# A change to a kernel

A Trainium2 kernel in Tile. Each change is traced through the code before it is run; then its result is given, and at the end why.

## The inputs

From the reference program:

~~~python
D_MODEL = 1024
BATCH = 1
SEQ = 512
DEPTH = 1
N_HEADS = 8
HEAD_DIM = 128
ATTN_WIDTH = N_HEADS * HEAD_DIM
ROPE_THETA = 10000.0
IDX_HEADS = 8
IDX_DIM = 64
IDX_TOPK_MAX = 256
Q_BLOCK = 32
SGU_GROUPS = 8
SGU_WIDTH = 1024
SGU_GROUP_DIM = SGU_WIDTH // SGU_GROUPS
CHUNK = 128
N_GROUPS = 4
EXPERTS_PER_GROUP = 8
N_EXPERTS = N_GROUPS * EXPERTS_PER_GROUP
TOP_K_INNER = 2
D_EXPERT = 256
NORM_EPS = 1e-6
SPLIT_SIZES = (ATTN_WIDTH, ATTN_WIDTH, ATTN_WIDTH,
               IDX_HEADS * IDX_DIM, IDX_DIM, IDX_HEADS,
               SGU_WIDTH, SGU_WIDTH,
               D_MODEL, D_MODEL)
D_IN_PROJ = sum(SPLIT_SIZES)
N_META = 16
BLOCK = 128
LEAD_PAD = BLOCK - N_META
SB_HEAD_DIM = 64
SB_WIDTH = D_MODEL // 2
SB_HEADS = SB_WIDTH // SB_HEAD_DIM
HG_HEAD_DIM = 128
HG_WIDTH = D_MODEL - SB_WIDTH
HG_HEADS = HG_WIDTH // HG_HEAD_DIM
MIX_WIDTH = SB_WIDTH + HG_WIDTH
IN_SPLITS = [SB_WIDTH, SB_WIDTH, SB_WIDTH, HG_WIDTH, HG_WIDTH, HG_WIDTH, HG_WIDTH]
EPS = 1e-6
def setup_inputs(seed=0):
    out = dict(first_inputs(seed))
    for name, value in second_inputs(seed + 1).items():
        if name != "x":
            out[name + "_2"] = value
    return out
def setup_inputs(seed=0):
    import zlib
    import numpy as np
    out = dict(_drawn_inputs(seed))
    spreads = {}
    factors = {'sgu_norm_g': 3.725,
     'b_router_group': 2.747,
     'sb_gain_2': 10.021,
     'hg_gain_2': 17.275,
     'b_router_group_2': 14.6,
     'b_router_expert_2': 24.56,
     'g_final_2': 7.452,
     'b_router_expert': 6.842,
     'g_ffn_2': 5.787}
    for name, (base, spread) in spreads.items():
        noise = np.random.default_rng([zlib.crc32(name.encode()), seed]).standard_normal(out[name].shape)
        drawn = base * np.exp(spread * noise) if base else spread * noise
        out[name] = __import__('jax').numpy.asarray(drawn.astype(out[name].dtype))
    for name, factor in factors.items():
        out[name] = (out[name] * factor).astype(out[name].dtype)
    return out
~~~

## The kernel

This version passes the check below. Parts that the changes do not touch are left out, as marked.

~~~python
import itertools
from contextlib import ExitStack
import numpy as np
import concourse.bass as bass
import concourse.tile as tile
from concourse import mybir
from concourse._compat import with_exitstack
F32 = mybir.dt.float32
F32R = mybir.dt.float32r
BF16 = mybir.dt.bfloat16
I32 = mybir.dt.int32
U32 = mybir.dt.uint32
# ... lines 13 to 17 left out
T = 512
D = 1024
NT = T // 128
KD = D // 128
# ... lines 22 to 39 left out
def after(K, x, y):
    K.tc.add_manual_dep(x.ins, y.ins.name, mybir.DependencyInfo(mybir.DependencyClass.NoSync,
                                                                mybir.DependencyReason.DATA), reason="order")
def position_gap(K, pool, behind=None):
# ... lines 44 to 49 left out
def rsqrt(K, pool, a, n, name, keep=None):
# ... lines 51 to 54 left out
    nc.vector.tensor_scalar(sh, a.bitcast(I32), 1, None, op0=ALU.logical_shift_right)
# ... lines 56 to 82 left out
    def __init__(self, K, pool, nr=4, nb=3):
        self.K, self.pool, self.nr, self.nb = K, pool, nr, nb
# ... lines 85 to 116 left out
    def tile(self, shape, dt, name, tag=None, bufs=None):
        return self.pool.tile(shape, dt, name=name, tag=self.tag, bufs=self.n)
# ... lines 119 to 131 left out
def proj_col(K, W, acc_pool, src, c0, xh, xl, evac, nb=4):
# ... lines 133 to 144 left out
def proj_tok2(K, W, acc_pool, src, c0, xh, xl, evac, extra=None):
# ... lines 146 to 160 left out
def proj_col2(K, W, acc_pool, src, c0, xh, xl, evac, ws=()):
# ... lines 162 to 174 left out
    K.nc.scalar.activation(junk, x, AF.Square, accum_out=out)
def transpose_split(K, work, psp, x_of, r, gainT, hi, lo, name, nps=4, tag="ps"):
    nc = K.nc
    dg = work.tile([128, NT, 128], F32, name=name + "dg")
# ... lines 179 to 181 left out
        ps = psp.tile([128, NT, 128], F32, name=f"{name}p{k}", tag=tag, bufs=nps)
# ... lines 183 to 191 left out
    pss = [psp.tile([128, NT, 128], F32, name=f"{name}p{k}") for k in range(KD)]
# ... lines 193 to 202 left out
    ps = psp.tile([128, NT, 128], F32, name=name + "al")
    for t in range(NT):
        dg = work.tile([128, 512], F32, name=f"{name}dg{t}", tag="rpa", bufs=2)[:, 0:128]
# ... lines 206 to 236 left out
    K.cos = pool.tile([128, NT, 64], F32, name="cos")
    K.sin = pool.tile([128, NT, 64], F32, name="sin")
    K.nsin = pool.tile([128, NT, 64], F32, name="nsin")
    nc.scalar.activation(K.sin, rs, AF.Sin)
    nc.scalar.activation(K.cos, rc, AF.Sin)
def rope(K, work, src, t, heads, half, name, out=None):
# ... lines 243 to 247 left out
    s4 = src.rearrange("p (h two d) -> p h two d", two=2, d=half)
# ... lines 249 to 269 left out
        self.tiles, self.n, self.i = tiles, n, 0
# ... lines 271 to 273 left out
        per = self.n // len(self.tiles)
# ... lines 275 to 277 left out
        self.of, self.i = tile_, 0
    def tile(self, shape, dt, **kw):
        c = self.i % self.of.shape[1]
        self.i += 1
        return self.of[:, c:c + 1].bitcast(dt)
def dense1(K, tc, A, later=None, router=None, dump=None):
# ... lines 284 to 288 left out
    def P(name, stack=st, **kw):
        return stack.enter_context(tc.tile_pool(name=name, bufs=1, reuse_waits="tile", **kw))
    with st:
        cst = P("d1c")
        wp = P("d1w")
        small = st.enter_context(tc.tile_pool(name="d1s", bufs=2, reuse_waits="tile"))
# ... lines 295 to 303 left out
        with tc.tile_pool(name="d1x0", bufs=1, side="right", reuse_waits="tile") as x0:
# ... lines 305 to 312 left out
            with tc.tile_pool(name="d1tp", bufs=1, space=PSUM, reuse_waits="tile") as tp:
# ... lines 314 to 370 left out
                ps = psp.tile([128, 512], F32, name=f"sp{i}_{h}", tag="ps")
# ... lines 372 to 384 left out
                m8 = work.tile([128, 8], F32, name=f"m8_{i}_{q}", tag="m8", bufs=2)
# ... lines 386 to 430 left out
                nm = small.tile([128, 1], F32, name=f"nm{u}", tag="nm", bufs=4)
# ... lines 432 to 494 left out
        with tc.tile_pool(name="d1y", bufs=1, reuse_waits="tile") as yp_:
# ... lines 496 to 507 left out
                ps = psp.tile([128, 4, 128], F32, name=f"mx{gg}", tag="ps")
# ... lines 509 to 558 left out
        rows, junk = block("rows"), block("junk")
        K.table = nc.scalar.preload_act_table_set("natural_log_exp_and_others")
# ... lines 561 to 579 left out
CAP = 64
NE = 32
NPAIR = NE // 2
NOV = 16
OVER_AT = 3
URGENT = 500
FAR = 65536.0
def iota(K, pool, name, n, step, base, chan=0, behind=None):
# ... lines 588 to 595 left out
    K.tri = pool.tile([128, 128], BF16, name="tri")
    nc.vector.tensor_scalar(K.tri, jp, 0.0, None, op0=ALU.is_gt)
    K.ones = pool.tile([128, 128], BF16, name="onesb")
    nc.vector.memset(K.ones, 1.0)
    K.w4 = iota(K, pool, "w4", 4, -1, 8, behind=behind)
    K.i32 = iota(K, pool, "i32", 32, 1, 0, behind=behind)
ROWS = 2 * T
NOWHERE = 2.0 * ROWS
# ... lines 604 to 609 left out
    K.i256 = iota(K, pool, "i256", 256, 1, 0)
    K.e64 = iota(K, pool, "e64", 32, CAP, 0)
    K.sid = iota(K, pool, "sid", 32, 128, 0, 1)
    K.s0 = iota(K, pool, "s0", 32, 128, 0)
    K.back = iota(K, pool, "back", 2 * NT, 128, -int(NOWHERE), 1)
# ... lines 615 to 617 left out
def load_router(K, A, tiles, behind=None):
# ... lines 619 to 625 left out
    for h in range(2):
        rows = slice(h * 512, (h + 1) * 512)
# ... lines 628 to 632 left out
class Chosen:
    def __init__(self, pool):
        self.lg = pool.tile([128, NT, 36], F32, name="lg")
        self.rr = pool.tile([128, NT], F32, name="rr")
        self.gm = pool.tile([128, NT], F32, name="gm")
        self.m8 = pool.tile([128, NT, 8], F32, name="m8")
        self.idx = pool.tile([128, NT, 2], F32, name="idx")
        self.rank = pool.tile([128, NT, 2], F32, name="rank")
        self.slot = pool.tile([128, NT, 2], F32, name="slot")
        self.ohs = pool.tile([128, NT, NE], BF16, name="ohs")
class RouterFront:
    def __init__(self, K, keep, routers, small, work, sfx, bank, rows, junk):
        self.K, self.bank, self.rows, self.junk, self.small, self.sfx = K, bank, rows, junk, small, sfx
        self.gT, self.wr, self.br = routers
        self.keep, self.work = keep, work
        self.at = {}
    def turn(self, t):
        K, nc = self.K, self.K.nc
        hs = K.h[:, t, :]
# ... lines 652 to 675 left out
        self.at[t] = sq, mTs
    def logits(self, t):
        K, nc = self.K, self.K.nc
# ... lines 679 to 683 left out
        nc.scalar.activation(y, y, AF.Exp, scale=-0.5)
# ... lines 685 to 687 left out
        ps = self.bank(f"mlg{t}" + self.sfx)
# ... lines 689 to 693 left out
    def choose(self, t):
        K, nc, keep, V = self.K, self.K.nc, self.keep, self.K.nc.vector
        L, w = keep.lg[:, t, :], self.work(f"mw{t}" + self.sfx)
        gm, m8 = keep.gm[:, t:t + 1], keep.m8[:, t, :]
        gw, bg, gn = w[:, 0:4], w[:, 4:8], w[:, 8:9]
        el, ix, oh = w[:, 16:48], w[:, 48:56].bitcast(U32), [w[:, 56:88], w[:, 88:120]]
        V.tensor_reduce(gm, L[:, 0:4], axis=mybir.AxisListType.X, op=ALU.max)
        V.scalar_tensor_tensor(gw, L[:, 0:4], gm, K.w4, op0=ALU.is_equal, op1=ALU.mult)
        V.tensor_reduce(gn, gw, axis=mybir.AxisListType.X, op=ALU.max)
# ... lines 703 to 709 left out
        V.tensor_scalar(oh[0], K.i32, i0, None, op0=ALU.is_equal)
        V.scalar_tensor_tensor(keep.ohs[:, t, :], K.i32, i1, oh[0], op0=ALU.is_equal, op1=ALU.add)
        V.tensor_scalar(oh[1], K.i32, i1, None, op0=ALU.is_equal)
        self.at[t] = oh, w[:, 120:124]
    def place(self, t):
        K, nc, keep, V = self.K, self.K.nc, self.keep, self.K.nc.vector
        oh, w = self.at.pop(t)
        ps = self.bank(f"mrk{t}" + self.sfx)[:, 0:NE]
        for u in range(t):
            nc.tensor.matmul(ps, K.ones, keep.ohs[:, u, :], start=(u == 0), stop=False)
        K.ranked = nc.tensor.matmul(ps, K.tri, keep.ohs[:, t, :], start=(t == 0), stop=True)
# ... lines 721 to 729 left out
class Ring:
    def __init__(self, K, pools, name):
        self.K, self.pools, self.name, self.i, self.last = K, pools, name, 0, None
# ... lines 733 to 737 left out
    def fill(self, dst, src):
        d = self.K.nc.sync.dma_start(dst, src)
        if self.last is not None:
            after(self.K, d, self.last)
# ... lines 742 to 746 left out
def moe(K, tc, A, sfx, F, first, second, nleft, nring, nlast, order, whole=(), meanwhile=None, out=None):
    nc = K.nc
    st = ExitStack()
    NF = F // 128
    turns = 1 if nlast else 2
    with st:
        P = lambda name, stack=st, **kw: stack.enter_context(tc.tile_pool(name=name + sfx, bufs=1, reuse_waits="tile", **kw))
        rp = P("mring", side="right")
        rp2 = P("mring2", side="right")
        xc = P("mxn")
        lp = P("mringl")
# ... lines 758 to 764 stand in the diff
        py_ = P("mpy", space=PSUM)
        def bank(name, tag):
            return (pg if tag in ("g", "tp") else py_).tile([128, 512], F32, name=name, tag=tag, bufs=2)
        ring = Ring(K, [lp] * nleft + [rp] * (nring - nleft - nlast) + [rp2] * nlast, "rg" + sfx)
        def firsts(p):
            return [(e, nm, hf, A[nm][0, e, hf * 512:(hf + 1) * 512, :].rearrange("(p k) n -> p k n", k=4), [128, 4, 512])
                    for nm in first for hf in range(2) for e in (2 * p, 2 * p + 1)]
        def seconds(p):
# ... lines 773 to 787 stand in the diff
            while nxt[0] < len(jobs) and ring.i < nring + n + (n >= spare):
                if late and nxt[0] == len(jobs) - 2:
                    break
                e, nm, hf, src, shape = jobs[nxt[0]]
                nxt[0] += 1
                wt[e, nm, hf] = ring.load(src, shape)
            if late and nxt[0] == len(jobs) - 2 and ring.i + 1 < nring + n + (n >= spare):
                nxt[0] += 2
                places = [ring.place(j[4]) for j in jobs[-2:]]
                for q in range(2):
                    for (e, nm, hf, src, shape), t in zip(jobs[-2:], places):
                        wt[e, nm, hf] = t
                        c = slice(q * 512, q * 512 + 512)
                        ring.fill(t[:, :, c], src[:, :, c])
# ... lines 802 to 807 stand in the diff
        mi = cst.tile([1, 64], I32, name="mi" + sfx)
        sfr = cst.tile([128, 2, T], U16, name="sfr" + sfx)
        ohs0 = [xn.tile([128, 2, 256], F32R, name="oh0" + sfx)]
        ohs0.append(xt.tile([128, 2, 256], F32R, name="oh1" + sfx, **(dict(tag="xT", bufs=3) if nlast else {})))
        xnh, xnl = {}, {}
        for t in (NT - 1, *range(NT - 1)):
            xnh[t], xnl[t] = ((xc if t > 1 else xn).tile([128, 2, 4, 128], F32R, name=f"xn{i}{t}" + sfx, tag=f"xn{i}{t}",
                                                          bufs=1) for i in "hl")
        def one_hot(ohs, t, s0, s1, n):
            oh = ohs[t // 2][:, t % 2, 0:n]
# ... lines 818 to 834 stand in the diff
                if n == 128:
                    xT = both[:, 4 * h:4 * h + 4, :]
                else:
                    xT = xt.tile([128, 4, n], F32, name=f"xT{h}" + name, tag="xT", bufs=3)
                res.append(xT)
                for k2 in range(2):
                    ps = bank(f"xp{h}{k2}" + name, "tp").rearrange("p (a b) -> p a b", a=2)[:, :, 0:n]
                    for k in range(2):
                        for t in range(NT):
                            nc.tensor.matmul(ps[:, k, :], xnh[t][:, h, 2 * k2 + k, :], oh[t], start=(t == 0),
                                             stop=False)
                            nc.tensor.matmul(ps[:, k, :], xnl[t][:, h, 2 * k2 + k, :], oh[t], start=False,
                                             stop=(t == NT - 1))
                    kk = h * 4 + k2 * 2
                    nc.vector.tensor_tensor(xT[:, k2 * 2:k2 * 2 + 2, :], ps,
                                            gT[:, kk:kk + 2, None].to_broadcast([128, 2, n]), op=ALU.mult)
            return res
        def first_dispatch():
            pss = {(h, k2): bank(f"xp{h}{k2}0" + sfx, ("g", "tp")[h]).rearrange("p (a b) -> p a b", a=2)
                   for h in range(2) for k2 in range(2)}
            for t in range(NT):
                oh = one_hot(ohs0, t, keep.slot[:, t, 0:1], keep.slot[:, t, 1:2], 256)
                for h in range(2):
                    hc = columns(K, t, h)
                    for kk in range(4):
                        ps = pss[h, kk // 2][:, kk % 2, :]
                        first = t == 0 and kk % 2 == 0
# ... lines 862 to 864 left out
                        else:
                            m = nc.tensor.matmul(ps, xnh[t][:, h, kk, :], oh, start=first, stop=False,
                                                 skip_group_check=True)
                            nc.tensor.matmul(ps, xnl[t][:, h, kk, :], oh, start=False, stop=(t == NT - 1),
                                             skip_group_check=True)
                        after(K, m, getattr(K, order[t][h]))
            res = []
            for h in range(2):
                xT = xt.tile([128, 4, 256], F32, name=f"xT{h}0" + sfx, tag="xT", bufs=3)
                res.append(xT)
                for kk in range(2):
                    nc.scalar.activation(xT[:, kk, :], pss[h, 0][:, kk, :], AF.Copy, scale=gT[:, h * 4 + kk:h * 4 + kk + 1])
                nc.vector.tensor_tensor(xT[:, 2:4, :], pss[h, 1],
                                        gT[:, h * 4 + 2:h * 4 + 4, None].to_broadcast([128, 2, 256]), op=ALU.mult)
            return res
        keep = A["front"]
        rr = keep.rr
        for t in (NT - 1, *range(NT - 1)):
            for h in range(2):
                nc.scalar.activation(xnh[t][:, h], columns(K, t, h), AF.Copy)
# ... lines 885 to 985 stand in the diff
            return aT
        def gu(pss):
# ... lines 988 to 1003 stand in the diff
                if q == 0:
                    K.rows_high, K.rows_low = hi, lo
                ys.append((yh, yl))
            return C, ys
        def send(py, gate, rows, name):
            y = wk.tile([128, D], F32, name="ys" + name, tag="y", bufs=2)
            nc.scalar.activation(y[:, 0:512], py[0], AF.Copy, scale=gate)
            nc.vector.tensor_scalar(y[:, 512:D], py[1], gate, None, op0=ALU.mult)
            nc.gpsimd.indirect_dma_start(yd, bass.IndirectOffsetOnAxis(ap=rows, axis=0), y, None,
                                         bounds_check=ROWS - 1, oob_is_err=False)
        def come_back():
            for k in range(2):
# ... lines 1016 to 1034 stand in the diff
            def whole(self, t, tag):
                self.pss[t] = [bank(f"f{t}{q}", tag) for q in range(2)]
                for q in range(2):
                    nc.tensor.matmul(self.pss[t][q], K.ident, K.h[:, t, q * 512:(q + 1) * 512], start=True, stop=False)
            def split(self, t, hi, lo):
                nc.scalar.activation(hi, K.h[:, t, :], AF.Copy)
                nc.vector.tensor_tensor(lo, K.h[:, t, :], f32(hi), op=ALU.subtract)
                self.parts[t] = hi, lo
            def halves(self, t, tag, identr):
                self.pss[t] = [bank(f"f{t}{q}", tag) for q in range(2)]
                for q in range(2):
                    for i, x in enumerate(self.parts[t]):
                        nc.tensor.matmul(self.pss[t][q], identr, x[:, q * 512:(q + 1) * 512], start=(i == 0), stop=False)
            def add(self, t, C, ys, qs=range(2), stop=False):
                for q in qs:
                    for y in ys[q]:
                        nc.tensor.matmul(self.pss[t][q], C[:, t * 128:(t + 1) * 128], y, start=False,
                                         stop=(stop and y is ys[q][1]))
        def finish(sums, identr, C, ys):
# ... lines 1054 to 1072 left out
            def result(t):
# ... lines 1074 to 1076 left out
                act(y, y, AF.Exp, scale=-0.5)
# ... lines 1078 to 1080 left out
                for q in range(2):
                    c = slice(q * 512, (q + 1) * 512)
                    o = os[t // 2][:, t % 2, c]
                    nc.vector.scalar_tensor_tensor(o, sums.pss[t][q], r, gf[:, c], op0=ALU.mult, op1=ALU.mult)
                    nc.sync.dma_start(out[0, t * 128:(t + 1) * 128, c], o)
            for t, q in ((0, 0), (1, 0), (0, 1), (1, 1)):
                square(t, q)
            result(0)
            square(2, 0)
            square(2, 1)
            result(1)
            square(3, 0)
# ... lines 1093 to 1103 stand in the diff
                    with tc.For_i(0, n_over, 1) as j:
                        e = nc.values_load(mi[0:1, bass.ds(j, 1)], engines=[mybir.EngineType.SP], min_val=0,
                                           max_val=NE - 1,
                                           skip_runtime_bounds_check_because="it was held below the number of experts")
                        b3 = ov.tile([128, 3], F32, name="ob3")
                        for i, src in enumerate((K.s0, gsl[:, 0, :], gsl[:, 1, :])):
# ... lines 1110 to 1116 stand in the diff
                            pss.append(ps)
                            for hf in range(2):
                                nc.sync.dma_start(w1, A[nm][0, bass.ds(e, 1), hf * 512:(hf + 1) * 512, :]
                                                  .rearrange("o (p k) n -> p (o k) n", k=4))
# ... lines 1121 to 1127 stand in the diff
                                              .rearrange("o (p k) n -> p (o k) n", k=2))
                            for k in range(2):
                                f = hf * 2 + k
                                for q in range(2):
# ... lines 1132 to 1153 stand in the diff
            todo = [(q, f, s) for q in range(2) for f in range(NF) for s in range(2)]
# ... lines 1155 to 1192 stand in the diff
            sums = Sums()
            sums.whole(0, "c")
            hi, lo = ([ring.place([128, 2, D], F32R) for i in range(2)] for j in range(2))
            identr = wk1.tile([128, 128], F32R, name="identr", tag="sg", bufs=turns)
            nc.scalar.activation(identr, K.ident, AF.Copy)
            for t in (1, 2):
                sums.split(t, hi[t // 2][:, t % 2, :], lo[t // 2][:, t % 2, :])
            fetch(per - 4 * len(first))
            sums.halves(1, "tp", identr)
            C, ys = gated(second_products(late[0], aTs[late[0]]), *places(late[0]))
            t = NT - 1
            for q in range(2):
                ps = bank(f"c{q}{t}l", "g")
                for i, y in enumerate(ys[q]):
                    nc.tensor.matmul(ps, C[:, t * 128:(t + 1) * 128], y, start=(i == 0), stop=(i == 1))
                hs = K.h[:, t, q * 512:(q + 1) * 512]
# ... lines 1209 to 1219 left out
TM = T + NM
def mask_tiles(K, pool):
    K.uneg, K.umeta = (pool.tile([128, 128], F32R, name=n) for n in ("uneg", "umeta"))
    K.oneg = pool.tile([128, 128], F32, name="oneg")
    K.heads = pool.tile([128, 2], F32, name="heads")
    K.lev = [pool.tile([128, 128], mybir.dt.uint8, name=f"lv{i}") for i in range(7)]
# ... lines 1226 to 1239 left out
def dense2_masks(K, temp):
# ... lines 1241 to 1261 left out
    nc.vector.tensor_scalar(real, real, float(NM), None, op0=ALU.is_lt)
# ... lines 1263 to 1266 left out
    nc.vector.scalar_tensor_tensor(um, xf, 32.0, f32(K.uneg), op0=ALU.is_lt, op1=ALU.mult)
# ... lines 1268 to 1275 left out
    for lg in range(7):
        B = float(1 << lg)
# ... lines 1278 to 1280 left out
        nc.vector.scalar_tensor_tensor(K.lev[lg], xf, B, hi, op0=ALU.is_ge, op1=ALU.mult)
# ... lines 1282 to 1292 left out
def dense2(K, tc, A, router, dump=None):
# ... lines 1294 to 1298 left out
    def P(name, stack=st, **kw):
        return stack.enter_context(tc.tile_pool(name=name, bufs=1, reuse_waits="tile", **kw))
    with st:
        cst = P("d2c")
        small = st.enter_context(tc.tile_pool(name="d2s", bufs=2, reuse_waits="tile"))
# ... lines 1304 to 1324 left out
        def bank(name, tag="ps"):
            return (psz if tag == "z" else psp).tile([128, 512], F32, name=name, tag=tag, bufs=BANKS[tag])
        gm, gfm, gain, lbl = (K.vecs[:, 8 * i:8 * i + 8] for i in range(4))
# ... lines 1328 to 1340 left out
        with tc.tile_pool(name="d2x0", bufs=1, side="right", reuse_waits="tile") as x0:
# ... lines 1342 to 1345 left out
            for k in range(KD):
# ... lines 1347 to 1350 left out
                lo = nc.vector.scalar_tensor_tensor(rl_[:, k, :], ps, gfm[:, k:k + 1], f32(rx[:, k, :]), op0=ALU.mult,
# ... lines 1352 to 1375 left out
                dg = x0.tile([128, 128], F32, name=f"n2dg{t}", tag="dg", bufs=2)
# ... lines 1377 to 1426 left out
        first = hp.tile([128, T], F32, name="first")
# ... lines 1428 to 1433 left out
        def levels(h):
            lf = hp.tile([128, TM], F32, name=f"lf{h}", tag="lf", bufs=1)
# ... lines 1436 to 1446 left out
            for lg in range(7):
                B = 1 << lg
                nb = T // (2 * B)
                v4 = lambda ap: ap.rearrange("p (n two b) -> p n two b", two=2, b=B)
                x = hp.tile([128, T], F32, name=f"x{h}{lg}", tag="X", bufs=3)
# ... lines 1452 to 1463 left out
            qe = hp.tile([128, T], F32, name=f"qe{h}", tag="X", bufs=3)
# ... lines 1465 to 1507 left out
            sq = hp.tile([128, T], F32, name=f"hsq{h}", tag="X", bufs=3)
# ... lines 1509 to 1756 left out
def block_pair_kernel(ctx: ExitStack, tc: tile.TileContext, A: dict, out: bass.AP):
    nc = tc.nc
    K = Ctx()
    K.nc, K.tc = nc, tc
    g = ctx.enter_context(tc.tile_pool(name="glob", bufs=1, reuse_waits="tile"))
    gd = ctx.enter_context(tc.tile_pool(name="gdram", bufs=1, space=DRAM))
    K.h = g.tile([128, NT, D], F32, name="hres")
    K.hd = gd.tile([T, D], F32, name="hd")
    K.yd = [gd.tile([ROWS, D], F32, name=f"yd{i}") for i in range(2)]
# ... lines 1766 to 1769 left out
    for i, s in ((1, ""), (2, "_2")):
        B = dict(A)
# ... lines 1772 to 1782 left out
    K.vecs = g.tile([128, 36], F32, name="vecs")
    K.ident = g.tile([128, 128], F32, name="ident")
    K.onef = g.tile([128, 128], F32, name="onef")
# ... lines 1786 to 1793 left out
    mask_tiles(K, masks.enter_context(tc.tile_pool(name="masks", bufs=1, reuse_waits="tile")))
# ... lines 1795 to 1826 left out
~~~

## The check

Each version is built for the chip and then run in the instruction-level simulator with its race detector on. The run must end, and the outputs must be finite and agree with the reference within bounds. A version can fail by a data race, a semaphore race, a deadlock, NaN or inf, wrong values, a read of memory that it has not written, or a refusal by the build. The simulator fills memory that was never written with NaN and refuses most reads of bytes that still belong to an earlier tile. Tile gives a tile its slot at its first write; tiles of one tag take their slots in the order in which the code first writes them, while other ready work may be reordered; a deadlock over slots is found when the kernel is built.

## Change 1, to the kernel above

~~~diff
--- before.py
+++ after.py
@@ -758,7 +758,7 @@
         xt = P("mx")
         cst = P("mc")
         wk1 = P("mw1") if nlast else None
-        P("mgap").tile([128, 152 if nlast else 88], F32, name="gap" + sfx)
+        P("mgap").tile([128, 80 if nlast else 16], F32, name="gap" + sfx)
         xn = P("mn")
         small = st.enter_context(tc.tile_pool(name="ms" + sfx, bufs=2, reuse_waits="tile"))
         pg = P("mpg", space=PSUM)
@@ -773,15 +773,15 @@
             return [(e, second, hf, A[second][0, e, hf * 256:(hf + 1) * 256, :].rearrange("(p k) n -> p k n", k=2),
                      [128, 2, 1024]) for hf in range(NF // 2) for e in (2 * p, 2 * p + 1)]
         late = list(range(NPAIR - 2, NPAIR)) if out is not None else []
-        jobs = []
+        jobs = firsts(0)
         for p in range(NPAIR):
-            jobs += firsts(p) + (seconds(p) if p not in late else [])
+            jobs += (firsts(p + 1) if p + 1 < NPAIR else []) + (seconds(p) if p not in late else [])
         for p in late:
             jobs += seconds(p)
         wt = {}
         used, nxt = [0], [0]
         per = 4 * len(first) + NF
-        spare = nring + OVER_AT * per + 4 * len(first) - 1 if nlast else len(jobs)
+        spare = nring + (OVER_AT + 1) * 4 * len(first) + OVER_AT * NF - 1 if nlast else 2 * len(jobs)
         def fetch(done, less=0):
             used[0] += done
             n = used[0] - less
@@ -802,6 +802,9 @@
         fetch(0)
         gT, wr, br = A["routers"]
         sf = cst.tile([128, 2, NT], F32, name="sf" + sfx)
+        gates = cst.tile([128, 2, NT], F32, name="gates" + sfx)
+        nb = cst.tile([128, NE], F32, name="nb" + sfx)
+        inc = cst.tile([128, NE], F32, name="inc" + sfx)
         gsl = cst.tile([128, 2, 32], F32, name="gsl" + sfx)
         to = cst.tile([128, 32], I32, name="to" + sfx)
         yd = K.yd[int(sfx) - 1]
@@ -818,17 +821,16 @@
             nc.vector.tensor_scalar(oh, K.i256[:, 0:n], s0, None, op0=ALU.is_equal)
             nc.vector.scalar_tensor_tensor(oh, K.i256[:, 0:n], s1, f32(oh), op0=ALU.is_equal, op1=ALU.add)
             return oh
-        def dispatch(base, n, name, behind=None):
+        def places_of(base, n, name, sl=None):
             rel = small.tile([128, 2, NT], F32, name="rel" + name, tag="rel", bufs=2)
-            i = nc.vector.tensor_scalar(rel, sf, base, None, op0=ALU.subtract)
-            if behind is not None:
-                after(K, i, behind)
+            nc.vector.tensor_scalar(rel, of(keep.slot) if sl is None else sl, base, None, op0=ALU.subtract)
             if nlast:
                 both = wk.tile([128, 2, 2, 256], F32R, name="ohs" + name, tag="y", bufs=2)
                 ohs = [both[:, 0], both[:, 1]]
             else:
                 ohs = ohs0
-            oh = [one_hot(ohs, t, rel[:, 0, t:t + 1], rel[:, 1, t:t + 1], n) for t in range(NT)]
+            return [one_hot(ohs, t, rel[:, 0, t:t + 1], rel[:, 1, t:t + 1], n) for t in range(NT)]
+        def dispatch(oh, n, name):
             res = []
             both = xt.tile([128, KD, n], F32, name="xT" + name, tag="xT", bufs=3) if n == 128 else None
             for h in range(2):
@@ -885,101 +887,91 @@
                 nc.gpsimd.tensor_tensor(xnl[t][:, h], columns(K, t, h), f32(xnh[t][:, h]), op=ALU.subtract)
         with tc.high_priority(offset=URGENT):
             xT0 = first_dispatch()
+        def of(ap):
+            return ap.rearrange("p t k -> p k t")
+        def slots(to_gsl, to_rows, sl, c0, pool, tiles=None):
+            if tiles is None:
+                tiles = (pool.tile([128, 8], I32, name=f"si{c0}"), pool.tile([128, 2, 8], I32, name=f"qi{c0}"),
+                         pool.tile([128, 2, 8], F32, name=f"qf{c0}"),
+                         lambda c: pool.tile([128, 128], F32, name=f"oq{c}", tag="oq", bufs=2),
+                         lambda c: pool.tile([128, 3, 16], F32, name=f"op{c}", tag="op", bufs=2))
+            si, qi, qf, oq_of, op_of = tiles
+            nc.vector.tensor_copy(si.rearrange("p (k t) -> p k t", k=2), sl)
+            nc.vector.tensor_scalar(qi[:, 0, :], si, 127, None, op0=ALU.bitwise_and)
+            nc.vector.tensor_scalar(qi[:, 1, :], si, 7, None, op0=ALU.logical_shift_right)
+            nc.vector.tensor_copy(qf, qi)
+            ps = bank(f"mtb{c0}", "y")[:, 0:48]
+            for c in range(8):
+                oq, op = oq_of(c), op_of(c)
+                nc.vector.tensor_scalar(oq, K.i256[:, 0:128], qf[:, 0, c:c + 1], None, op0=ALU.is_equal)
+                t = c % NT
+                for i, v in enumerate((gates[:, c // NT, t:t + 1], rr[:, t:t + 1], K.back[:, c:c + 1])):
+                    nc.vector.tensor_scalar(op[:, i, :], K.i256[:, c0:c0 + 16], qf[:, 1, c:c + 1], v,
+                                            op0=ALU.is_equal, op1=ALU.mult)
+                nc.tensor.matmul(ps, oq, op.rearrange("p a b -> p (a b)"), start=(c == 0), stop=(c == 7))
+            nc.vector.tensor_copy(to_gsl[:, :, c0:c0 + 16], ps[:, 0:32].rearrange("p (a b) -> p a b", a=2))
+            nc.vector.tensor_scalar(to_rows[:, c0:c0 + 16], ps[:, 32:48], NOWHERE, None, op0=ALU.add)
+        def slots_of_rows():
+            y = wk.tile([128, D], F32, name="sfl" + sfx, tag="y", bufs=2)
+            lim, lo = y[:, 0:8], y[:, 8:16].bitcast(I32)
+            lf = y[:, 16:24]
+            lim3, lf3 = (x.rearrange("p (k t) -> p k t", k=2) for x in (lim, lf))
+            nc.vector.tensor_scalar(lim3, of(keep.slot), 4095.0, None, op0=ALU.min)
+            nc.vector.tensor_copy(lo, lim)
+            nc.vector.tensor_scalar(lo, lo, 127, None, op0=ALU.bitwise_and)
+            nc.vector.tensor_copy(lf, lo)
+            nc.vector.tensor_sub(lim, lim, lf)
+            dg = y[:, 512:1024].bitcast(BF16).rearrange("p (i t c) -> p i t c", i=2, t=NT)
+            for k in range(2):
+                ps = bank(f"msr{k}", "y")
+                for i, x in enumerate((lim3, lf3)):
+                    nc.vector.tensor_tensor(dg[:, i], K.ident[:, None, :].to_broadcast([128, NT, 128]),
+                                            x[:, k, :, None].to_broadcast([128, NT, 128]), op=ALU.mult)
+                    nc.tensor.matmul(ps, K.ones, dg[:, i].rearrange("p t c -> p (t c)"), start=(i == 0), stop=(i == 1))
+                nc.scalar.activation(sfr[:, k, :], ps, AF.Copy)
         with tc.tile_pool(name="mr" + sfx, bufs=1, reuse_waits="tile") as rt:
             def tile_(name, shape, dt=F32):
                 return rt.tile(shape, dt, name=name)
             def tt(out, a, b, op):
                 return nc.vector.tensor_tensor(out, a, b, op=op)
-            def of(ap):
-                return ap.rearrange("p t k -> p k t")
             ps = bank("mct", "y")[:, 0:NE]
             for t in range(NT):
                 nc.tensor.matmul(ps, K.ones, keep.ohs[:, t, :], start=(t == 0), stop=(t == NT - 1))
+            d4 = tile_("d4", [128, NT, 4])
+            tt(d4, keep.lg[:, :, 0:4], keep.gm[:, :, None].to_broadcast([128, NT, 4]), ALU.subtract)
+            nc.scalar.activation(d4, d4, AF.Exp)
+            ex = tile_("ex", [128, NT])
+            tt(ex, keep.m8[:, :, 1], keep.m8[:, :, 0], ALU.subtract)
+            nc.scalar.activation(ex, ex, AF.Exp)
+            pg_ = tile_("pgp", [128, NT])
+            nc.vector.tensor_reduce(pg_, d4, axis=mybir.AxisListType.X, op=ALU.add)
+            dn = tile_("dn", [128, NT])
+            nc.vector.scalar_tensor_tensor(dn, ex, 1.0, pg_, op0=ALU.add, op1=ALU.mult)
+            nc.vector.reciprocal(gates[:, 0, :], dn)
+            tt(gates[:, 1, :], gates[:, 0, :], ex, ALU.mult)
+            slots(gsl, to, of(keep.slot), 0, rt)
             cnt = tile_("cnt", [128, NE])
             nc.vector.tensor_copy(cnt, ps)
-            nb = tile_("nb", [128, NE])
             nc.vector.tensor_scalar(nb, cnt, float(CAP), None, op0=ALU.is_gt)
             for j in range(1, 4):
                 nc.vector.scalar_tensor_tensor(nb, cnt, float(CAP + 128 * j), nb, op0=ALU.is_gt, op1=ALU.add)
-            inc = tile_("inc", [128, NE])
             zer = tile_("zer", [128, NE])
             nc.vector.memset(zer, 0.0)
             nc.vector.tensor_tensor_scan(inc, nb, zer, 0.0, op0=ALU.add, op1=ALU.add)
-            dl = tile_("dl", [128, NE])
-            tt(dl, inc, nb, ALU.subtract)
-            nc.vector.tensor_scalar(dl, dl, 128.0, float(NE * CAP - CAP), op0=ALU.mult, op1=ALU.add)
-            tt(dl, dl, K.e64, ALU.subtract)
-            oh = tile_("oh", [128, 2, NT, NE])
-            tt(oh, K.i32[:, None, None, :].to_broadcast([128, 2, NT, NE]),
-               of(keep.idx)[:, :, :, None].to_broadcast([128, 2, NT, NE]), ALU.is_equal)
-            tt(oh, oh, dl[:, None, None, :].to_broadcast([128, 2, NT, NE]), ALU.mult)
-            nc.vector.tensor_reduce(sf, oh, axis=mybir.AxisListType.X, op=ALU.add)
-            far = tile_("far", [128, 2, NT])
-            nc.vector.tensor_scalar(far, of(keep.rank), float(CAP), None, op0=ALU.is_ge)
-            tt(sf, sf, far, ALU.mult)
-            nc.vector.scalar_tensor_tensor(far, of(keep.idx), float(CAP), of(keep.rank), op0=ALU.mult, op1=ALU.add)
-            tt(sf, sf, far, ALU.add)
-            le = tile_("le", [1, NOV, NE])
-            nc.vector.tensor_tensor(le, inc[0:1, None, :].to_broadcast([1, NOV, NE]),
-                                    K.i256[0:1, 0:NOV, None].to_broadcast([1, NOV, NE]), op=ALU.is_le)
-            mf = tile_("mf", [1, 64])
-            nc.vector.memset(mf, 0.0)
-            nc.vector.tensor_reduce(mf[:, 0:NOV], le, axis=mybir.AxisListType.X, op=ALU.add)
-            nc.vector.tensor_scalar(mf[:, 0:NOV], mf[:, 0:NOV], float(NE - 1), None, op0=ALU.min)
-            nc.vector.tensor_copy(mf[:, 32:33], inc[0:1, NE - 1:NE])
-            nc.vector.tensor_copy(mi, mf)
-            d4 = tile_("d4", [128, NT, 4])
-            tt(d4, keep.lg[:, :, 0:4], keep.gm[:, :, None].to_broadcast([128, NT, 4]), ALU.subtract)
-            nc.scalar.activation(d4, d4, AF.Exp)
-            pg_ = tile_("pgp", [128, NT])
-            nc.vector.tensor_reduce(pg_, d4, axis=mybir.AxisListType.X, op=ALU.add)
-            nc.vector.reciprocal(pg_, pg_)
-            ex = tile_("ex", [128, NT])
-            tt(ex, keep.m8[:, :, 1], keep.m8[:, :, 0], ALU.subtract)
-            nc.scalar.activation(ex, ex, AF.Exp)
-            dn = tile_("dn", [128, NT])
-            nc.vector.tensor_scalar(dn, ex, 1.0, None, op0=ALU.add)
-            nc.vector.reciprocal(dn, dn)
-            gates = tile_("gates", [128, 2, NT])
-            tt(gates[:, 0, :], dn, pg_, ALU.mult)
-            tt(gates[:, 1, :], gates[:, 0, :], ex, ALU.mult)
-            si = tile_("si", [128, 8], I32)
-            nc.vector.tensor_copy(si, sf.rearrange("p k t -> p (k t)"))
-            qi = tile_("qi", [128, 2, 8], I32)
-            nc.vector.tensor_scalar(qi[:, 0, :], si, 127, None, op0=ALU.bitwise_and)
-            nc.vector.tensor_scalar(qi[:, 1, :], si, 7, None, op0=ALU.logical_shift_right)
-            qf = tile_("qf", [128, 2, 8])
-            nc.vector.tensor_copy(qf, qi)
-            ps = bank("mtb", "y")
-            for c in range(8):
-                oq = rt.tile([128, 128], F32, name=f"oq{c}", tag="oq", bufs=2)
-                nc.vector.tensor_scalar(oq, K.i256[:, 0:128], qf[:, 0, c:c + 1], None, op0=ALU.is_equal)
-                op = rt.tile([128, 3, 32], F32, name=f"op{c}", tag="op", bufs=2)
-                t = c % NT
-                for i, v in enumerate((gates[:, c // NT, t:t + 1], rr[:, t:t + 1], K.back[:, c:c + 1])):
-                    nc.vector.tensor_scalar(op[:, i, :], K.i256[:, 0:32], qf[:, 1, c:c + 1], v,
-                                            op0=ALU.is_equal, op1=ALU.mult)
-                nc.tensor.matmul(ps[:, 0:96], oq, op.rearrange("p a b -> p (a b)"), start=(c == 0), stop=(c == 7))
-            nc.vector.tensor_copy(gsl, ps[:, 0:64].rearrange("p (a b) -> p a b", a=2))
-            nc.vector.tensor_scalar(to, ps[:, 64:96], NOWHERE, None, op0=ALU.add)
-            for k in range(2):
-                ps = bank(f"msr{k}", "c")
-                for t in range(NT):
-                    dg = rt.tile([128, 128], F32, name=f"dg{k}{t}", tag="oq", bufs=2)
-                    nc.vector.tensor_scalar(dg, K.ident, sf[:, k, t:t + 1], None, op0=ALU.mult)
-                    nc.tensor.matmul(ps[:, t * 128:(t + 1) * 128], K.onef, dg, start=True, stop=True)
-                nc.scalar.activation(sfr[:, k, :], ps, AF.Copy)
+            nc.vector.tensor_copy(mi[:, 32:33], inc[0:1, NE - 1:NE])
         wk = P("mw")
         wk1 = wk1 or wk
         steps = meanwhile(wk) if meanwhile else iter(())
-        def glu(ps_g, ps_u, scale, name, pool=None):
+        def glu(ps_g, ps_u, scale, name):
             sg = wk1.tile([128, F], F32, name="sg" + name, tag="sg", bufs=turns)
             nc.scalar.activation(sg, ps_g, AF.Silu, scale=scale)
-            K.gated = nc.vector.scalar_tensor_tensor(sg, ps_u, scale, sg, op0=ALU.mult, op1=ALU.mult)
+            nc.vector.scalar_tensor_tensor(sg, ps_u, scale, sg, op0=ALU.mult, op1=ALU.mult)
+            return sg
+        def turned(sg, name, pool=None):
             ps = bank("ap" + name, "tp")
             s4 = sg.rearrange("s (h p k) -> s h k p", h=NF // 2, k=2)
             for f in range(NF):
-                K.glued = nc.tensor.transpose(ps[:, f * 128:(f + 1) * 128], s4[:, f // 2, f % 2, :], K.ident)
+                in_turn(nc.tensor.transpose(ps[:, f * 128:(f + 1) * 128], s4[:, f // 2, f % 2, :], K.ident))
             aT = (pool or wk1).tile([128, NF, 128], F32, name="aT" + name, **(dict(tag="xT", bufs=3) if pool else
                                                                              dict(tag="aT", bufs=turns)))
             K.glu_end = nc.scalar.activation(aT, ps[:, 0:F].rearrange("p (f t) -> p f t", f=NF), AF.Copy)
@@ -988,16 +980,19 @@
             if F == 256:
                 return pss[0][:, 0:F], pss[0][:, F:2 * F]
             return pss[0], pss[1]
-        def gated(py, sid, gate, name, pool=None):
-            C = (pool or wk1).tile([128, T], F32R, name="C" + name, **(dict(tag="xT", bufs=3) if pool else
-                                                                       dict(tag="C", bufs=turns)))
-            i = nc.vector.tensor_scalar(C, sfr[:, 0, :], sid, None, op0=ALU.is_equal)
-            if name == str(OVER_AT + 1):
-                after(K, i, K.gated)
+        behind = [None]
+        def in_turn(m):
+            if behind[0] is not None:
+                after(K, m, behind[0])
+            behind[0] = m
+        def gated(py, sid, gate, name, c_pool=None, y_pool=None):
+            x = dict(tag="xT", bufs=3)
+            C = (c_pool or wk1).tile([128, T], F32R, name="C" + name, **(x if c_pool else dict(tag="C", bufs=turns)))
+            nc.vector.tensor_scalar(C, sfr[:, 0, :], sid, None, op0=ALU.is_equal)
             nc.vector.scalar_tensor_tensor(C, sfr[:, 1, :], sid, f32(C), op0=ALU.is_equal, op1=ALU.add)
             ys = []
             for q in range(2):
-                y = wk.tile([128, 2, 512], F32R, name=f"y{q}" + name, tag="y", bufs=2)
+                y = (y_pool or wk).tile([128, 2, 512], F32R, name=f"y{q}" + name, **(x if y_pool else dict(tag="y", bufs=2)))
                 yh, yl = y[:, 0, :], y[:, 1, :]
                 hi = nc.scalar.activation(yh, py[q], AF.Copy, scale=gate)
                 lo = nc.vector.scalar_tensor_tensor(yl, py[q], gate, f32(yh), op0=ALU.mult, op1=ALU.subtract)
@@ -1016,19 +1011,16 @@
                 for t in range(NT):
                     r = k * T + t * 128
                     nc.gpsimd.dma_start(K.h[:, t, :], yd[r:r + 128, :], accum_op=ALU.add)
-        def combine(py, sid, gate, name):
-            C, ys = gated(py, sid, gate, name)
-            for q in range(2):
-                for t in range(NT):
-                    ps = bank(f"c{q}{t}" + name, "c")
-                    for i, y in enumerate(ys[q]):
-                        m = nc.tensor.matmul(ps, C[:, t * 128:(t + 1) * 128], y, start=(i == 0), stop=(i == 1))
-                        if q and out is None and name == str(NPAIR - 2):
-                            held[0].append(m)
+        def combine(rows, q, part, pss):
+            for t in range(NT):
+                if not part:
+                    pss.append(bank(f"c{q}{t}", "cg"[t // 2]))
+                C, ys = rows[part]
+                for i, y in enumerate(ys[q]):
+                    nc.tensor.matmul(pss[t], C[:, t * 128:(t + 1) * 128], y, start=(part + i == 0), stop=(part + i == 2))
+                if part:
                     hs = K.h[:, t, q * 512:(q + 1) * 512]
-                    a = nc.vector.tensor_add(hs, ps, hs)
-                    if q and out is None and name == str(NPAIR - 2):
-                        held[1].append(a)
+                    nc.vector.tensor_add(hs, pss[t], hs)
         class Sums:
             def __init__(self):
                 self.pss, self.parts = {}, {}
@@ -1093,11 +1085,41 @@
             result(2)
             square(3, 1)
             result(3)
+        def overflow():
+            sc = wk.tile([128, D], F32, name="ovs" + sfx, tag="y", bufs=2)
+            oh = sc[:, 0:256].rearrange("p (k t e) -> p k t e", k=2, t=NT)
+            dl, le, mf = sc[:, 256:288], sc[0:1, 288:800].rearrange("p (j e) -> p j e", j=NOV), sc[0:1, 800:832]
+            far = sc[:, 832:840].rearrange("p (k t) -> p k t", k=2)
+            si, qi = sc[:, 840:848].bitcast(I32), sc[:, 848:864].bitcast(I32).rearrange("p (i c) -> p i c", i=2)
+            qf = sc[:, 864:880].rearrange("p (i c) -> p i c", i=2)
+            def tt(out, a, b, op):
+                return nc.vector.tensor_tensor(out, a, b, op=op)
+            tt(dl, inc, nb, ALU.subtract)
+            nc.vector.tensor_scalar(dl, dl, 128.0, float(NE * CAP - CAP), op0=ALU.mult, op1=ALU.add)
+            tt(dl, dl, K.e64, ALU.subtract)
+            tt(oh, K.i32[:, None, None, :].to_broadcast([128, 2, NT, NE]),
+               of(keep.idx)[:, :, :, None].to_broadcast([128, 2, NT, NE]), ALU.is_equal)
+            tt(oh, oh, dl[:, None, None, :].to_broadcast([128, 2, NT, NE]), ALU.mult)
+            nc.vector.tensor_reduce(sf, oh, axis=mybir.AxisListType.X, op=ALU.add)
+            nc.vector.tensor_scalar(far, of(keep.rank), float(CAP), None, op0=ALU.is_ge)
+            tt(sf, sf, far, ALU.mult)
+            nc.vector.scalar_tensor_tensor(far, of(keep.idx), float(CAP), of(keep.rank), op0=ALU.mult, op1=ALU.add)
+            tt(sf, sf, far, ALU.add)
+            tt(le, inc[0:1, None, :].to_broadcast([1, NOV, NE]), K.i256[0:1, 0:NOV, None].to_broadcast([1, NOV, NE]),
+               ALU.is_le)
+            nc.vector.tensor_reduce(mf[:, 0:NOV], le, axis=mybir.AxisListType.X, op=ALU.add)
+            nc.vector.tensor_scalar(mf[:, 0:NOV], mf[:, 0:NOV], float(NE - 1), None, op0=ALU.min)
+            nc.vector.tensor_copy(mi[:, 0:NOV], mf[:, 0:NOV])
+            sc2 = wk.tile([128, D], F32, name="ovt" + sfx, tag="y", bufs=2)
+            slots(gsl, to, sf, 16, None,
+                  (si, qi, qf, lambda c: sc2[:, 128 * (c % 4):128 * (c % 4) + 128],
+                   lambda c: sc2[:, 512 + 48 * (c % 4):560 + 48 * (c % 4)].rearrange("p (i c) -> p i c", i=3)))
         def beyond():
             n_over = nc.values_load(mi[0:1, 32:33], min_val=0, max_val=NOV,
                                     skip_runtime_bounds_check_because="1024 assignments make at most 15 blocks")
             w = ring.place([128, 2048]) if nlast else None
             with tc.If(n_over > 0):
+                overflow()
                 with tc.tile_pool(name="mo" + sfx, bufs=1, reuse_waits="tile") as ov:
                     w = w or ov.tile([128, 2048], F32, name="ow")
                     w1, w2 = (w.rearrange("p (a b) -> p a b", a=a) for a in (4, 2))
@@ -1110,7 +1132,7 @@
                             nc.vector.tensor_copy(b3[:, i:i + 1], src[:, bass.ds(j + NPAIR, 1)])
                         bi = ov.tile([128, 1], I32, name="obi")
                         nc.vector.tensor_copy(bi, to[:, bass.ds(j + NPAIR, 1)])
-                        xT = dispatch(b3[:, 0:1], 128, "o")
+                        xT = dispatch(places_of(b3[:, 0:1], 128, "o", sf), 128, "o")
                         pss = []
                         for i, nm in enumerate(first):
                             ps = bank(f"og{i}", "g" if len(first) > 1 else "c")
@@ -1121,7 +1143,9 @@
                                 for k in range(4):
                                     kk = hf * 4 + k
                                     nc.tensor.matmul(ps, xT[hf][:, k, :], w1[:, k, :], start=(kk == 0), stop=(kk == KD - 1))
-                        aT = glu(*gu(pss), b3[:, 2:3], "o")
+                        behind[0] = None
+                        aT = turned(glu(*gu(pss), b3[:, 2:3], "o"), "o")
+                        behind[0] = None
                         py = [bank(f"oy{q}", "y") for q in range(2)]
                         for hf in range(NF // 2):
                             nc.sync.dma_start(w2, A[second][0, bass.ds(e, 1), hf * 256:(hf + 1) * 256, :]
@@ -1132,22 +1156,18 @@
                                     nc.tensor.matmul(py[q], aT[:, f, :], w2[:, k, q * 512:(q + 1) * 512], start=(f == 0),
                                                      stop=(f == NF - 1))
                         send(py, b3[:, 1:2], bi, "o")
-        def first_products(p, xT):
-            fetch(4 * len(first), p == OVER_AT and nlast > 0)
+        def first_products(p, xT, middle):
             c0 = 128 * (p % 2)
-            pss = []
+            pss = [bank(f"gg{i}_{p}", "c" if len(first) > 1 and p % 2 else "g") for i in range(len(first))]
             for i, nm in enumerate(first):
-                ps = bank(f"gg{i}_{p}", "c" if len(first) > 1 and p % 2 else "g")
-                pss.append(ps)
                 for kk in range(KD):
+                    if i * KD + kk == len(first) * KD // 2:
+                        middle()
                     for s in range(2):
-                        m = nc.tensor.matmul(ps[64 * s:64 * s + 64, :], xT[kk // 4][:, kk % 4, c0 + 64 * s:c0 + 64 * s + 64],
-                                         wt[2 * p + s, nm, kk // 4][:, kk % 4, :], start=(kk == 0), stop=(kk == KD - 1))
-                        if p == OVER_AT + 1:
-                            after(K, m, K.glued)
-            if out is None and p == NPAIR - 1:
-                for c in held[0]:
-                    after(K, c, m)
+                        in_turn(nc.tensor.matmul(pss[i][64 * s:64 * s + 64, :],
+                                                 xT[kk // 4][:, kk % 4, c0 + 64 * s:c0 + 64 * s + 64],
+                                                 wt[2 * p + s, nm, kk // 4][:, kk % 4, :], start=(kk == 0),
+                                                 stop=(kk == KD - 1)))
             return pss
         def second_products(p, aT):
             py = [bank(f"py{q}_{p}", "y") for q in range(2)]
@@ -1155,38 +1175,51 @@
             if out is not None and p == NPAIR - 1:
                 todo.sort(key=lambda j: j[1] >= NF - 2)
             for q, f, s in todo:
-                nc.tensor.matmul(py[q][64 * s:64 * s + 64, :], aT[:, f, 64 * s:64 * s + 64],
-                                 wt[2 * p + s, second, f // 2][:, f % 2, q * 512:(q + 1) * 512],
-                                 start=(f == 0), stop=(f == NF - 1))
+                m = nc.tensor.matmul(py[q][64 * s:64 * s + 64, :], aT[:, f, 64 * s:64 * s + 64],
+                                     wt[2 * p + s, second, f // 2][:, f % 2, q * 512:(q + 1) * 512],
+                                     start=(f == 0), stop=(f == NF - 1))
+                if p not in late:
+                    in_turn(m)
             return py
         def places(p):
             return K.sid[:, p:p + 1], gsl[:, 0, p:p + 1], str(p)
-        held = [], []
-        xT, aTs = xT0, {}
+        xT, sg, aTs = xT0, {}, {}
         for p in range(NPAIR):
-            pss = first_products(p, xT)
+            fetch(4 * len(first))
             if p % 2 and p + 1 < NPAIR:
-                xT = dispatch(128.0 * (p + 1), 256, str(p + 1), K.gated if p > OVER_AT else None)
+                oh = places_of(128.0 * (p + 1), 256, str(p + 1))
+            def middle():
+                if p:
+                    aTs[p - 1] = turned(sg.pop(p - 1), str(p - 1))
+            pss = first_products(p, xT, middle)
+            sg[p] = glu(*gu(pss), gsl[:, 1, p:p + 1], str(p))
+            if p and p - 1 not in late:
+                fetch(NF, p == OVER_AT and nlast > 0)
+                py = second_products(p - 1, aTs[p - 1])
+                if p < NPAIR - 1:
+                    send(py, gsl[:, 0, p - 1:p], to[:, p - 1:p], str(p - 1))
+                    if p == NPAIR - 2:
+                        come_back()
+            if p % 2 and p + 1 < NPAIR:
+                xT = dispatch(oh, 256, str(p + 1))
             if p == OVER_AT:
                 beyond()
-            if p not in late:
-                fetch(per - 4 * len(first))
-            aTs[p] = glu(*gu(pss), gsl[:, 1, p:p + 1], str(p), xt if p in late[1:] else None)
-            if p in late:
-                continue
-            if p == NPAIR - 1:
-                for a in held[1]:
-                    after(K, a, K.gated)
-            py = second_products(p, aTs[p])
-            if p < NPAIR - 2:
-                send(py, gsl[:, 0, p:p + 1], to[:, p:p + 1], str(p))
-                if p == NPAIR - 3:
-                    come_back()
-            else:
-                combine(py, *places(p))
+            if p == NPAIR // 2:
+                slots_of_rows()
             if p > OVER_AT:
                 for _ in range(3):
                     next(steps, None)
+        aT = turned(sg.pop(NPAIR - 1), str(NPAIR - 1), xt if late else None)
+        aTs[NPAIR - 1] = aT
+        if not late:
+            pss = [[], []]
+            rows = [gated(py, *places(NPAIR - 2), None, xt)]
+            combine(rows, 0, 0, pss[0])
+            fetch(NF)
+            rows.append(gated(second_products(NPAIR - 1, aT), *places(NPAIR - 1)))
+            combine(rows, 0, 1, pss[0])
+            for part in range(2):
+                combine(rows, 1, part, pss[1])
         for _ in steps:
             pass
         if late:
~~~

### Trace

1. The diff, in order.
 - `mgap`: 152/88 floats become 80/16.
 - `jobs`: `firsts(p + 1)` now precedes `seconds(p)`; `spare` is recomputed.
 - `cst` gains `gates`, `nb`, `inc`.
 - `dispatch` is split into `places_of` (tags `rel`, and `y` if `nlast`) and `dispatch(oh, ...)` (tag `xT`).
 - New `slots` writes `gsl` and `to` in 16-column halves; new `slots_of_rows` writes `sfr` through a `y` tile and the two "y" banks.
 - The `mr` block shrinks; `sf` and `mi[:, 0:16]` move into `overflow`.
 - `glu` splits into `glu` (tag `sg`) and `turned` (bank "tp", tag `aT`).
 - `in_turn` chains PE instructions; `gated` and `combine` change pools and banks.
 - `beyond` calls `overflow` inside the `If`, and `turned(glu(...))` inside the loop.
 - The main loop is skewed: the transpose and second products of pair p-1 run in trip p.

2. Space in `cst` and `mgap`. The new tiles take 8 + 32 + 32 = 72 floats per partition, 288 bytes. The gap loses 152 - 80 = 72 and 88 - 16 = 72 floats. The sum is unchanged.

3. Does the job order match the use order? `jobs` runs firsts(0), firsts(1), seconds(0), firsts(2), seconds(1), and so on. Trip 0 uses firsts(0); trip 1 uses firsts(1), then seconds(0); trip 2 uses firsts(2), then seconds(1). At p = 15, `firsts(16)` is excluded by `p + 1 < NPAIR`. The ring is consumed in its filling order.

4. Are bytes read that nobody now writes? `mi = mf` is gone. `values_load(mi[0:1, 32:33])` reads what `nc.vector.tensor_copy(mi[:, 32:33], inc[0:1, NE - 1:NE])` wrote. Inside the loop, `mi[0:1, bass.ds(j, 1)]` has j below 16 and is covered by `mi[:, 0:NOV]` in `overflow`. `gsl` and `to` columns 0..15 come from `slots(..., 0, rt)`; columns 16..31 are read only at `j + NPAIR`, after `slots(gsl, to, sf, 16, ...)`. `sf` is read only with that branch taken. All closed by those lines.

5. Do the scratch regions in `overflow` overlap? `oh` is 0:256, `dl` 256:288, `le` 288:800 (16 x 32 = 512), `mf` 800:832, `far` 832:840, `si` 840:848, `qi` 848:864, `qf` 864:880. They are disjoint and below 1024. In `sc2`, `oq` uses 0:512 and `op` uses 512 + 48*3 + 48 = 704 at most. `sc` and `sc2` fill the two `y` slots, and `oh` of trip 3 has already been consumed by `dispatch(oh, 256, ...)` before `beyond()`. That closes.

6. `slots_of_rows`. Slots are held to 4095 and split into a multiple of 128 (at most 3968, five significant bits) and a remainder up to 127 (seven bits), both exact in bf16. `dg` is 1024 bf16 elements in 512 floats. Two accumulating matmuls of 512 columns fill one bank, and the Trainium skill's PSUM page allows 512 fp32 per matmul. The `K.sid` columns read by `places` stop at 15, at most 2047, so the value 4095 matches none. The unseen lines that set `keep.slot` for ranks past CAP decide its far value; `first_dispatch` already compares those slots with 0..255.

7. PSUM banks in the skewed loop. "y" holds `py` of p-1 until `send` reads it; "tp" holds one transpose bank in `middle`; "g"/"c" hold `pss`, read by `glu` in the same trip. In `slots`, "y" supplies one bank. No count exceeds 2 here.

8. The `in_turn` chain. Every edge runs from an earlier instruction in the code to a later one. At the overflow loop `behind[0] = None` stands before and after `turned`, so no edge crosses the block. The chain alone makes no cycle; slots must be counted.

9. Tag `sg`. `sg = wk1.tile([128, F], F32, name="sg" + name, tag="sg", bufs=turns)` with `turns = 1 if nlast else 2`. Main loop: trip 0 writes sg0; trip 1's `middle` reads it in `turned(sg.pop(0))`; then trip 1 writes sg1. Within plain trips one slot suffices: the previous tile is read before the next is written.

10. Trip 3 (`OVER_AT` = 3) with `nlast` nonzero. `middle` turns sg2; then `sg[p] = glu(...)` writes sg3 into the only slot. Next come `second_products(2)`, `send`, `dispatch(oh, 256, "4")`, and `if p == OVER_AT: beyond()`. Who reads sg3? Only `turned(sg.pop(3))`, called from `middle` of trip 4, after `beyond()` in the code. Inside `beyond`, `aT = turned(glu(*gu(pss), b3[:, 2:3], "o"), "o")` first-writes `sgo`, same pool `wk1`, same tag, one buffer.

11. Does anything free sg3 before the `If`? In the code before the change, `beyond()` stood before `aTs[p] = glu(...)`, and `glu` held its transposes, so no `sg` tile was live at the block. Now sg3 is live across it. The block is scheduled as one unit that outside work cannot interleave with, and the trip-4 transposes follow it. `behind[0] = None` on leaving only removes an ordering edge; the transposes still sit half-way through trip 4's first products. So `sgo` waits for sg3's release, and that release waits for instructions that come after the block.

12. Could the other case escape? With `nlast` zero `turns` is 2, so sg3 and `sgo` fit. The calls of `moe` are left out. The `nlast` branches (`P("mw1")`, the gap sizes, `ohs0`, `spare`) exist for a call with `nlast` above 0, and the diff maintains both values.

13. Remaining places. `aT` in the loop: aT2 was consumed by `second_products(2)` before `beyond`, so one slot serves. `xT`: two live tiles for trip 4 plus `both` is three of three. The non-late tail keeps two `C` tiles live under tag `C`, which needs `turns` = 2 in that call; whether it has `nlast` is in lines left out.

14. Weighing. Data flow, written bytes and PSUM counts close. The `sg` tag needs two slots across the overflow block and has one wherever `nlast` is set. Slots are allotted at build, whether or not any expert overflows at run time, so this comes before any value is computed. The forecast is a deadlock over slots found when the kernel is built; the doubt is whether scheduling can lift trip 4's transposes ahead of the block.

Verdict before the run: it deadlocks (chance of passing: 17 in 100).

### Result

The version deadlocked.

~~~text
DeadlockException: Deadlock detected!
Tile sgo_12041 (needed by I-11847, BassTileConditionalBlock from kernel.py::1121) is waiting for a slot of tag 'sg' of pool 'mw12' (bufs=1); all of that tag's slots are held by sg3_11732.
Tile rg259_12070 (needed by I-12071, InstDMACopy from kernel.py::739) is waiting for a slot of tag 'ring14' of pool 'mring22' (bufs=1); all of that tag's slots are held by rg244_11634.
If the tiles on a line above must be live at the same time, raise bufs= for their tag or give some of them another tag.
  line 1856, in kernel: with tile.TileContext(nc) as tc:
~~~

## Trying a fix

Step 10 found it, with step 11: `sgo_12041`, wanted by conditional block I-11847, meets `sg3_11732` in the one `sg` slot of `mw12`. The line for `rg259_12070`, refused the `ring14` slot held by `rg244_11634`, likely follows, its readers standing behind the block. Tag `C` is idle there.

~~~diff
--- before.py
+++ after.py
@@ -964,5 +964,5 @@
         steps = meanwhile(wk) if meanwhile else iter(())
         def glu(ps_g, ps_u, scale, name):
-            sg = wk1.tile([128, F], F32, name="sg" + name, tag="sg", bufs=turns)
+            sg = wk1.tile([128, F], F32, name="sg" + name, tag="C" if name == "o" else "sg", bufs=turns)
             nc.scalar.activation(sg, ps_g, AF.Silu, scale=scale)
             nc.vector.scalar_tensor_tensor(sg, ps_u, scale, sg, op0=ALU.mult, op1=ALU.mult)
~~~

With `sgo` under tag `C`, `sg3` can stay live across the block until trip 4 transposes it. The first `C` tile comes only in the tail, and its 512 floats hold `F`, at most one bank's 512 columns, so no bytes are added. The tags `aT`, `xT` and `y` have free slots at the block by count. The risk left is a second fault, hidden so far, in the skewed tail or in left-out lines, since no value has yet been computed. Chance of passing: 77 in 100.

The patched version passed the check.

The run confirms that moving `sgo` to tag `C` closes the deadlock and that no second fault appears in the check; the patched version was not run on a chip. The patch cures the fault for the check, keeps the skewed order. It ties `C` tiles to the release of `sgo`, which comes long before the tail. Calling the `ring14` line a consequence leaned on left-out lines; it went with the first fault.

## Why change 1 failed

The rule that decides the case is that tiles of one tag share its `bufs` slots and that an `If` is scheduled as one unit; the message confirms it for this pair. A tile live across the block therefore keeps its slot while the block asks for its own.

Before the change `beyond()` stood ahead of `glu`, and `glu` held its own transposes, so no `sg` tile was live at the block.

On a chip. The build stops while the instructions are being ordered, so no program exists and nothing reaches a chip.

The trace in hindsight. Steps 10 and 11 decided it, and they hold.

Step 12 rested on the left-out calls of `moe`; `bufs=1` on `mw12` settles that this call has `nlast` set. The doubt in step 14, whether trip 4's transposes could be lifted ahead of the block, is settled for this build: they were not. Step 13's doubt about two live `C` tiles in the tail did not come true: the patched version keeps those lines and passed.

To carry over. When a change delays the reader of a tile past a conditional block, check whether the block first-writes a tile of the same tag, and count that tag's `bufs` in every call of the function.
